# A change to a kernel

A Trainium2 kernel in Tile for eight cores. Each change is traced through the code before it is run; then its result is given, and at the end why.

## The inputs

From the reference program:

~~~python
D_MODEL = 1024
BATCH = 1
SEQ = 512
DEPTH = 1
N_MIXERS = 4
N_HEADS_PER_MIXER = 4
N_HEADS_TOTAL = N_MIXERS * N_HEADS_PER_MIXER
HEAD_DIM = D_MODEL // N_HEADS_TOTAL
GROUP_W = N_HEADS_PER_MIXER * HEAD_DIM
MIX_WIDTH = N_MIXERS * GROUP_W
PROJ_W = 12 * GROUP_W + N_HEADS_PER_MIXER
DIL_PATTERNS = ((128, 1), (512, 4), (2048, 16))
DIFF_DIM = HEAD_DIM // 2
MOBA_BLOCK = 256
MOBA_TOPK = 3
Q_BLOCK = 128
N_BUCKETS = 32
MAX_DISTANCE = 2048
N_BIAS_HEADS = 3 * N_HEADS_PER_MIXER
N_GROUPS = 4
EXPERTS_PER_GROUP = 8
N_EXPERTS = N_GROUPS * EXPERTS_PER_GROUP
TOP_K_INNER = 2
D_EXPERT = D_MODEL // 4
RMS_EPS = 1e-6
NEG_INF = -1e30
kernel_name = "hybrid_dilated_diff_moba_fox_hmoe"
_drawn_inputs = setup_float32
def setup_float32(seed: int = 0) -> dict:
    key = jax.random.key(0)
    ks = jax.random.split(key, 21)
    f32 = jnp.float32
    def nrm(k, shape, scale):
        return jax.random.normal(k, shape, f32) * scale
    return {
        "x": nrm(ks[0], (BATCH, SEQ, D_MODEL), 1.0),
        "rel_bias": nrm(ks[1], (N_BUCKETS, N_BIAS_HEADS), 0.5),
        "ln1": 1.0 + nrm(ks[2], (DEPTH, D_MODEL), 0.02),
        "w_in": nrm(ks[3], (DEPTH, D_MODEL, PROJ_W), D_MODEL ** -0.5),
        "w_out": nrm(ks[4], (DEPTH, MIX_WIDTH, D_MODEL), MIX_WIDTH ** -0.5),
        "lam_q1": nrm(ks[5], (DEPTH, DIFF_DIM), 0.1),
        "lam_k1": nrm(ks[6], (DEPTH, DIFF_DIM), 0.1),
        "lam_q2": nrm(ks[7], (DEPTH, DIFF_DIM), 0.1),
        "lam_k2": nrm(ks[8], (DEPTH, DIFF_DIM), 0.1),
        "subln_g": 1.0 + nrm(ks[9], (DEPTH, HEAD_DIM), 0.02),
        "b_forget": 2.0 + nrm(ks[10], (DEPTH, N_HEADS_PER_MIXER), 0.1),
        "ln2": 1.0 + nrm(ks[11], (DEPTH, D_MODEL), 0.02),
        "w_group": nrm(ks[12], (DEPTH, D_MODEL, N_GROUPS), D_MODEL ** -0.5),
        "b_group": nrm(ks[13], (DEPTH, N_GROUPS), 0.01),
        "w_expert": nrm(ks[14], (DEPTH, D_MODEL, N_EXPERTS), D_MODEL ** -0.5),
        "b_expert": nrm(ks[15], (DEPTH, N_GROUPS, EXPERTS_PER_GROUP), 0.01),
        "w_gate": nrm(ks[16], (DEPTH, N_EXPERTS, D_MODEL, D_EXPERT), D_MODEL ** -0.5),
        "w_up": nrm(ks[17], (DEPTH, N_EXPERTS, D_MODEL, D_EXPERT), D_MODEL ** -0.5),
        "w_down": nrm(ks[18], (DEPTH, N_EXPERTS, D_EXPERT, D_MODEL), D_EXPERT ** -0.5),
        "ln_f": 1.0 + nrm(ks[19], (D_MODEL,), 0.02),
    }
def setup_float32(seed=0):
    import zlib
    import numpy as np
    out = dict(_drawn_inputs(seed))
    spreads = {}
    factors = {'lam_q2': 4.813,
     'lam_k2': 5.969,
     'subln_g': 3.496,
     'b_forget': 25.424,
     'b_group': 27.539,
     'b_expert': 7.411,
     'ln_f': 8.024,
     'ln2': 2.823}
    for name, (base, spread) in spreads.items():
        noise = np.random.default_rng([zlib.crc32(name.encode()), seed]).standard_normal(out[name].shape)
        drawn = base * np.exp(spread * noise) if base else spread * noise
        out[name] = __import__('jax').numpy.asarray(drawn.astype(out[name].dtype))
    for name, factor in factors.items():
        out[name] = (out[name] * factor).astype(out[name].dtype)
    return out
def setup_inputs():
    return {k: jnp.asarray(v).astype(jnp.bfloat16) for k, v in setup_float32(0).items()}
~~~

## The kernel

This version passes the check below.

~~~python
import math
import ml_dtypes
import numpy as np
import concourse.bass as bass
from concourse import mybir
F32 = mybir.dt.float32
F16 = mybir.dt.float16
BF16 = mybir.dt.bfloat16
U32 = mybir.dt.uint32
ALU = mybir.AluOpType
ACT = mybir.ActivationFunctionType
AX = mybir.AxisListType
ET = mybir.EngineType
D = 1024
NTOK = 512
CAP = 64
EPC = 4
EPS = 1e-6
DEP = mybir.DependencyInfo(mybir.DependencyClass.Sync, mybir.DependencyReason.DATA)
GROUPS = [list(range(8))]
EIGHT = ("core_a", "core_b", "hbm")
def input_shard_spec():
    return {
        "w_gate": (None, EIGHT, None, None),
        "w_up": (None, EIGHT, None, None),
        "w_down": (None, EIGHT, None, None),
    }
def _bucket(dist):
    d = np.maximum(dist, 0)
    df = np.maximum(d, 1).astype(np.float32)
    large = 16 + (np.log(df / np.float32(16)).astype(np.float32)
                  / np.float32(math.log(2048 / 16)) * np.float32(16)).astype(np.int32)
    large = np.minimum(large, 31)
    return np.where(d < 16, d, large)
def _constants():
    eye = np.eye(128)
    p = np.arange(128)
    c16 = np.concatenate([
        eye,
        eye[::-1],
        np.triu(np.ones((128, 128)), 1),
        (p[:, None] % 32 == p[None, :] % 32).astype(np.float64),
        np.broadcast_to(np.arange(1, 65), (128, 64)),
        np.broadcast_to(np.arange(32), (128, 32)),
    ], axis=1).astype(np.float16)
    d = 511 - np.arange(640)
    oh = np.zeros((34, 640), np.float32)
    oh[_bucket(d), np.arange(640)] = 1.0
    oh[:32, d < 0] = 0.0
    oh[32] = np.where(d < 0, -60000.0, 0.0)
    n = (d <= 128).astype(np.float64) + (d % 4 == 0) + (d % 16 == 0)
    oh[33] = np.where(d >= 0, np.log(np.maximum(n, 1.0)), 0.0)
    oh[33] = np.where((d >= 0) & (n == 0), -60000.0, oh[33])
    fl = np.zeros((2, 128, 8), np.float32)
    for mp in range(2):
        fl[mp, :, 0] = 0.125
        if mp:
            fl[mp, 64:96, 0] = 32.0 ** -0.5
            fl[mp, 96:128, 0] = 0.0
            fl[mp, 96:128, 1] = 32.0 ** -0.5
        fl[mp, :, 2] = mp
        fl[mp, :, 3] = -mp
        fl[mp, 0:32, 4] = 1 - mp
        fl[mp, 32, 4] = 1
        fl[mp, 33, 4] = 1 - mp
        fl[mp, 0:33, 5] = 1
        fl[mp, :, 6] = -0.5 * mp
    return c16, oh.astype(np.float16), fl
def kernel(tc, ins, outs):
    nc = tc.nc
    pe, dve, act, pool, sp = nc.tensor, nc.vector, nc.scalar, nc.gpsimd, nc.sync
    c16_np, oh_np, fl_np = _constants()
    c16_d = nc.inline_tensor(c16_np, "c16_const")
    idb_d = nc.inline_tensor(np.eye(128).astype(ml_dtypes.bfloat16), "idb_const")
    oh_d = nc.inline_tensor(oh_np, "oh_const")
    fl_d = nc.inline_tensor(fl_np, "fl_const")
    gscr = nc.dram_tensor("gscr", [2, 640], F16)
    pid = nc.partition_id()
    hd = pid // 2
    mp = pid % 2
    mixer = (3 * mp, 2 - mp)
    x_in = ins["x"][0]
    w_in = ins["w_in"][0]
    with tc.sbuf_pool(name="per", bufs=1) as per, tc.sbuf_pool(name="wk", bufs=3) as wk:
        def T(shape, dt, name):
            return per.tile(shape, dt, name=name)
        warm = T([128, 512], BF16, "warm")
        dve.memset(warm[:], 0.0)
        x_sb = T([128, 4, D], BF16, "x_sb")
        wqk = T([128, 2, 8, 128], BF16, "wqk")
        wv = T([128, 8, 130], BF16, "wv")
        wo = T([128, 8, D], BF16, "wo")
        wgu = T([128, EPC, 8, 512], BF16, "wgu")
        wd = T([128, EPC, 2, D], BF16, "wd")
        c16 = T([128, 608], F16, "c16")
        lnr = T([8, 128], BF16, "lnr")
        lnr2 = T([8, 128], BF16, "lnr2")
        oh = T([34, 640], F16, "oh")
        rbb = T([34, 2, 1], BF16, "rbb")
        fl = T([128, 8], F32, "fl")
        lamt = T([128, 4, 32], BF16, "lamt")
        gsub = T([128, 64], BF16, "gsub")
        bfg = T([128, 1], BF16, "bfg")
        wr_b = T([128, 8, 36], BF16, "wr_b")
        brt = T([64, 36], BF16, "brt")
        lnf = T([128, 256], BF16, "lnf")
        xo = [T([128, 256], BF16, f"xo{g}") for g in range(2)]
        tb = T([128, 2, 512], F16, "tb")
        gp_sb = T([2, 640], F16, "gp_sb")
        identb = T([128, 128], BF16, "identb")
        identf = T([128, 128], F32, "identf")
        onesf = T([128, 128], F32, "onesf")
        ones16 = T([128, 128], F16, "ones16")
        uf = T([128, 128], F32, "uf")
        blkf = T([128, 128], F32, "blkf")
        mhalf = T([128, 4], F32, "mhalf")
        one_t = T([128, 1], F32, "one_t")
        dummy = T([128, 1], F32, "dummy")
        qT = T([128, NTOK], F16, "qT")
        q2 = T([128, NTOK], F16, "q2")
        kT = T([128, NTOK], F16, "kT")
        v_sb = T([128, 4, 128], F16, "v_sb")
        zt = T([128, 4], F32, "zt")
        lnT = T([128, 16], F32, "lnT")
        wr = T([128, 8, 36], F32, "wr")
        crow = T([2, NTOK], F16, "crow")
        xg = T([128, 8, NTOK], F16, "xg")
        rstd = T([128, 4], F32, "rstd")
        rstdb = T([128, NTOK], F32, "rstdb")
        rbl = T([34, 2], F16, "rbl")
        gv = T([128, 64], F32, "gv")
        lp = T([128, 2, 32], F32, "lp")
        ls = T([128, 2], F32, "ls")
        le = T([128, 2], F32, "le")
        nlam = T([128, 1], F32, "nlam")
        ident16, anti16, su16, blk16 = (c16[:, 128 * i:128 * i + 128] for i in range(4))
        iota64, iota32 = c16[:, 512:576], c16[:, 576:608]
        wsrc = w_in[:, 0:3072].rearrange("(k p) (m t h c) -> m t h p k c", p=128, m=4, t=3, h=4)
        wosrc = ins["w_out"][0].rearrange("(m h d) n -> m d h n", m=4, h=4)
        rbv = ins["rel_bias"].rearrange("b (m h) -> b m h", h=4)
        xov = x_in.rearrange("(c S p) (q f) -> S c p q f", c=4, S=8, q=4)
        dve.memset(rbb[:], 1.0)
        dve.memset(mhalf[:], -0.5)
        dve.memset(one_t[:], 1.0)
        with tc.psum_pool(name="ps1", bufs=1, reuse_waits="tile") as ps1, \
                tc.manual_schedule(engines={ET.SP, ET.Pool, ET.PE, ET.Activation}):
            for i in range(4):
                sp.dma_start(out=x_sb[:, :, 256 * i:256 * i + 256],
                             in_=x_in[:, 256 * i:256 * i + 256].rearrange("(m p) d -> p m d", p=128))
            for t in (2, 1, 0):
                for s in range(2):
                    dst = wv[:, :, 64 * s:64 * s + 64] if t == 2 else wqk[:, t, :, 64 * s:64 * s + 64]
                    sp.dma_start(out=dst, in_=wsrc[bass.ds(mixer[s], 1), t, bass.ds(hd, 1)].rearrange(
                        "a b p k c -> p (a b k) c"))
            act.dma_start(out=identb[:], in_=idb_d[:, :])
            act.dma_start(out=lnr[:], in_=ins["ln1"][0].rearrange("(k p) -> k p", p=128))
            act.dma_start(out=fl[:], in_=fl_d[bass.ds(mp, 1)].rearrange("o p c -> p (o c)"))
            act.dma_start(out=rbb[0:32, 0, :], in_=rbv[:, 0, bass.ds(hd, 1)], allow_slow_non_contiguous=True)
            act.dma_start(out=rbb[0:32, 1, :],
                          in_=rbv[:, bass.ds(2 - mp, 1), bass.ds(hd, 1)].rearrange("b m h -> b (m h)"),
                          allow_slow_non_contiguous=True)
            act.activation(dummy[:], one_t[:], ACT.Exp)
            pool.dma_start(out=oh[:], in_=oh_d[:, :])
            pool.dma_start(out=c16[:], in_=c16_d[:, :])
            pool.dma_start(out=wv[:, :, 128:129],
                           in_=w_in[:, bass.ds(3072 + hd, 1)].rearrange("(k p) o -> p k o", p=128),
                           allow_slow_non_contiguous=True)
            pool.dma_start(out=bfg[:], in_=ins["b_forget"][0:1, bass.ds(hd, 1)].broadcast_to([128, 1]))
            pool.dma_start(out=lnr2[:], in_=ins["ln2"][0].rearrange("(k p) -> k p", p=128))
            pool.memset(onesf[:], 1.0)
            pool.memset(ones16[:], 1.0)
            pool.tensor_copy(identf[:], identb[:])
            wps = ps1.tile([128, 512], F32, name="wps", tag="xt", bufs=2)
            for _ in range(7):
                pe.matmul(wps[:], lhsT=warm[:, 0:128], rhs=warm[:], start=True, stop=True)
            def transposes(k):
                xt = ps1.tile([128, NTOK], BF16, name="xt", tag="xt", bufs=2)
                for m in range(4):
                    pe.transpose(xt[:, m * 128:(m + 1) * 128], x_sb[:, m, k * 128:(k + 1) * 128], identb[:])
                dve.tensor_scalar(xg[:, k, :], xt[:], lnT[:, k:k + 1], None, ALU.mult)
            def ln_row(src, o):
                lnp = ps1.tile([128, 8], BF16, name="lnp", tag="msc", bufs=1)
                pe.transpose(lnp[:], src[:], identb[0:8, 0:8])
                dve.tensor_copy(lnT[:, o:o + 8], lnp[:])
            ln_row(lnr, 0)
            for k in range(4):
                transposes(k)
            dve.tensor_tensor(rbl[:], rbb[:, :, 0], fl[0:34, 4:6], ALU.mult)
            for (a, b) in ((0, 512), (512, 640)):
                gp = ps1.tile([2, 512], F32, name="gp", tag="msc", bufs=1)
                pe.matmul(gp[:, 0:b - a], lhsT=rbl[:], rhs=oh[:, a:b], start=True, stop=True)
                dve.tensor_copy(gp_sb[:, a:b], gp[:, 0:b - a])
            pool.dma_start(out=gscr[:, :], in_=gp_sb[:])
            sp.dma_start(out=tb[:], in_=bass.AP(gscr, 0, [[1, 128], [640, 2], [1, 512]]))
            for m in range(2):
                for s in range(2):
                    msrc = (0, 2) if m == 0 else (3, 1)
                    sp.dma_start(out=wo[64 * s:64 * s + 64, m::2, :], in_=wosrc[msrc[s]])
            for k in range(4, 8):
                transposes(k)
            ssq = T([128, 2, 4], F32, "ssq")
            for h in range(2):
                for m in range(4):
                    junk = wk.tile([128, 512], BF16, name="junk")
                    act.activation(junk[:], x_sb[:, m, 512 * h:512 * h + 512], ACT.Square,
                                   accum_out=ssq[:, h, m:m + 1])
            msq = T([128, 4], F32, "msq")
            pool.tensor_tensor(msq[:], ssq[:, 0], ssq[:, 1], ALU.add)
            pool.tensor_scalar(msq[:], msq[:], 1.0 / D, EPS, ALU.mult, ALU.add)
            pool.tensor_tensor(rstd[:], msq[:], mhalf[:], ALU.pow)
            pool.tensor_tensor(uf[:], su16, ident16, ALU.add)
            for i, nm in enumerate(("lam_q1", "lam_k1", "lam_q2", "lam_k2")):
                pool.dma_start(out=lamt[:, i, :], in_=ins[nm][0:1, :].broadcast_to([128, 32]))
            pool.dma_start(out=gsub[:], in_=ins["subln_g"][0:1, :].broadcast_to([128, 64]))
            pool.tensor_copy(blkf[:], blk16)
            pool.dma_start(out=wr_b[:, :, 0:4], in_=ins["w_group"][0].rearrange("(k p) e -> p k e", p=128))
            pool.dma_start(out=wr_b[:, :, 4:36], in_=ins["w_expert"][0].rearrange("(k p) e -> p k e", p=128))
            pool.tensor_tensor(lp[:], lamt[:, 0::2, :], lamt[:, 1::2, :], ALU.mult)
            pool.tensor_scalar(gv[:], gsub[:], 6.4, -1.0, ALU.mult, ALU.add)
            pool.tensor_scalar(gv[:], gv[:], fl[:, 2:3], 1.0, ALU.mult, ALU.add)
            pool.dma_start(out=brt[:, 0:4], in_=ins["b_group"][0:1, :].broadcast_to([64, 4]))
            pool.dma_start(out=brt[:, 4:36], in_=ins["b_expert"].rearrange("o g e -> o (g e)").broadcast_to([64, 32]))
            vps = [ps1.tile([128, 2, 129], F32, name=f"vp{i}") for i in range(2)]
            for m in range(4):
                for k in range(8):
                    pe.matmul(vps[m // 2][:, m % 2, :], lhsT=xg[:, k, m * 128:(m + 1) * 128], rhs=wv[:, k, 0:129],
                              start=k == 0, stop=k == 7)
            kp = ps1.tile([128, NTOK], F32, name="kp")
            qp = ps1.tile([128, NTOK], F32, name="qp")
            for k in range(8):
                pe.matmul(kp[:], lhsT=wqk[:, 1, k, :], rhs=xg[:, k, :], start=k == 0, stop=k == 7)
            for m in range(4):
                dve.tensor_scalar(zt[:, m:m + 1], vps[m // 2][:, m % 2, 128:129], rstd[:, m:m + 1], None, ALU.mult)
            zb = T([128, 4], F32, "zb")
            dve.tensor_scalar(zb[:], zt[:], bfg[:], None, ALU.add)
            zn = T([128, 4], F32, "zn")
            dve.scalar_tensor_tensor(zn[:], zb[:], -1.0, zb[:], ALU.mult, ALU.min)
            ze = T([128, 4], F32, "ze")
            act.activation(ze[:], zn[:], ACT.Exp)
            zl = T([128, 4], F32, "zl")
            act.activation(zl[:], ze[:], ACT.Ln, bias=one_t[:])
            lf = T([128, 4], F32, "lf")
            dve.scalar_tensor_tensor(lf[:], zb[:], 0.0, zl[:], ALU.min, ALU.subtract)
            rb_ps = ps1.tile([128, NTOK], F32, name="rb_ps", tag="xt", bufs=2)
            for m in range(4):
                dg = wk.tile([128, 128], F32, name="dg", bufs=4)
                dve.tensor_scalar(dg[:], identf[:], rstd[:, m:m + 1], None, ALU.mult)
                pe.matmul(rb_ps[:, m * 128:(m + 1) * 128], lhsT=onesf[:], rhs=dg[:], start=True, stop=True)
            act.copy(rstdb[:], rb_ps[:])
            dve.tensor_tensor(kT[:], kp[:], rstdb[:], ALU.mult)
            for k in range(8):
                pe.matmul(qp[:], lhsT=wqk[:, 0, k, :], rhs=xg[:, k, :], start=k == 0, stop=k == 7)
            dve.scalar_tensor_tensor(qT[:], qp[:], fl[:, 0:1], rstdb[:], ALU.mult, ALU.mult)
            dve.scalar_tensor_tensor(q2[64:128, :], qp[64:128, :], fl[64:128, 1:2], rstdb[64:128, :],
                                     ALU.mult, ALU.mult)
            dve.tensor_reduce(ls[:], lp[:], AX.X, ALU.add)
            act.activation(le[:], ls[:], ACT.Exp)
            dve.scalar_tensor_tensor(nlam[:], le[:, 1:2], 0.2, le[:, 0:1], ALU.subtract, ALU.subtract)
            dve.tensor_scalar(nlam[:], nlam[:], fl[:, 2:3], None, ALU.mult)
            for m in range(4):
                act.activation(v_sb[:, m], vps[m // 2][:, m % 2, 0:128], ACT.Copy, scale=rstd[:, m:m + 1])
            cp = ps1.tile([128, 4], F32, name="cp", tag="msc", bufs=1)
            pe.matmul(cp[:], lhsT=uf[:], rhs=lf[:], start=True, stop=False)
            for c in range(3):
                pe.matmul(cp[:, c + 1:4], lhsT=onesf[:], rhs=lf[:, c:c + 1].to_broadcast([128, 3 - c]),
                          start=False, stop=c == 2)
            nc_sb = T([128, 4], F32, "nc_sb")
            dve.tensor_scalar(nc_sb[:], cp[:], fl[:, 3:4], None, ALU.mult)
            chl = T([128, 4, 2], F16, "chl")
            dve.tensor_copy(chl[:, :, 0], nc_sb[:])
            dve.tensor_tensor(chl[:, :, 1], nc_sb[:], chl[:, :, 0], ALU.subtract)
            crp = ps1.tile([2, NTOK], F32, name="crp", tag="msc", bufs=1)
            for m in range(4):
                pe.matmul(crp[:, m * 128:(m + 1) * 128], lhsT=chl[:, m, :], rhs=ident16, start=True, stop=True)
            dve.tensor_copy(crow[:], crp[:])
            ln_row(lnr2, 8)
            pool.tensor_tensor(wr[:], wr_b[:], lnT[:, 8:16].unsqueeze(2).to_broadcast([128, 8, 36]), ALU.mult)
        with tc.manual_schedule(engines={ET.SP}):
            for g in (1, 0):
                for q in range(4):
                    sp.dma_start(out=xo[g][32 * q:32 * q + 32, :],
                                 in_=xov[bass.ds(pid, 1), 2 * g:2 * g + 2, :, q, :].rearrange("o c p f -> (o c) p f"))
            for q in range(4):
                sp.dma_start(out=lnf[32 * q:32 * q + 32, :],
                             in_=ins["ln_f"][256 * q:256 * q + 256].rearrange("(o d) -> o d", o=1).broadcast_to([32, 256]))
            big = []
            for e in range(EPC):
                for h in range(2):
                    for (i, nm) in enumerate(("w_gate", "w_up")):
                        big.append((wgu[:, e, 4 * h:4 * h + 4, 256 * i:256 * i + 256],
                                    ins[nm][0, e, 512 * h:512 * h + 512].rearrange("(k p) f -> p k f", p=128)))
            for e in range(EPC):
                for h in range(2):
                    big.append((wd[:, e, h, :], ins["w_down"][0, e, 128 * h:128 * h + 128, :]))
            queue = []
            for (o_, i_) in big:
                d_ = sp.dma_start(out=o_, in_=i_)
                queue.append(d_)
                if len(queue) > 4:
                    tc.add_manual_dep(d_.ins, queue[-5].ins.name, DEP)
        oT = [T([128, 8, 2, 16], F16, f"oT{g}") for g in range(2)]
        oR = [T([128, 8, 2, 16], F16, f"oR{g}") for g in range(2)]
        h2 = [T([128, 256], BF16, f"h2{g}") for g in range(2)]
        hall = [T([128, 4, 2, 256], BF16, f"hall{g}") for g in range(2)]
        comb = T([64, 32], F32, "comb")
        cw = T([128, 4, 4], F32, "cw")
        part = [T([128, 4, 2, 256], BF16, f"part{g}") for g in range(2)]
        red = [T([128, 8, 256], BF16, f"red{g}") for g in range(2)]
        of = [T([128, 256], BF16, f"of{g}") for g in range(2)]
        fin = [T([128, 4, 2, 256], BF16, f"fin{g}") for g in range(2)]
        shared = [t[:] for t in oR + hall + [cw] + red + fin]
        with tc.collective(replica_groups=GROUPS, shared_outs=shared, sems=9) as cc:
            sems = iter(cc.sems)
            def exchange(out, in_, **kw):
                sem = next(sems)
                inc = cc.remote_dma_broadcast_einops(out[:], in_[:], remote_sem=sem, **kw)
                cc.wait_inc(sem, inc, acquire=[out[:]])
            with tc.psum_pool(name="ps2", bufs=1, reuse_waits="tile") as ps2, \
                    tc.manual_schedule(engines={ET.PE, ET.Activation, ET.DVE}):
                units = [(ib, kind) for ib in (3, 2, 1, 0) for kind in ("y1", "y2", "x")]
                st = {}
                def score(ib, kind):
                    nk = 128 * (ib + 1)
                    slot = 0 if kind == "x" else 1
                    lo = 64 * slot
                    q = q2 if kind == "y2" else qT
                    s = ps2.tile([128, 512], F32, name="s", tag="s", bufs=4)
                    pe.matmul(s[:, 0:nk], lhsT=anti16, rhs=tb[:, slot, 384 - 128 * ib:512], start=True, stop=False)
                    if slot == 0:
                        pe.matmul(s[:, 0:nk], lhsT=ones16[0:2, :], rhs=crow[:, 0:nk], start=False, stop=False)
                    pe.matmul(s[:, 0:nk], lhsT=q[lo:lo + 64, 128 * ib:128 * ib + 128], rhs=kT[lo:lo + 64, 0:nk],
                              start=False, stop=True)
                    nm = wk.tile([128, 1], F32, name="nm", bufs=6)
                    dve.tensor_reduce(nm[:], s[:, 0:nk], AX.X, ALU.max, negate=True)
                    p = wk.tile([128, 512], F16, name="p", bufs=6)
                    l = wk.tile([128, 1], F32, name="l", bufs=8)
                    act.activation(p[:, 0:nk], s[:, 0:nk], ACT.Exp, bias=nm[:], accum_out=l[:])
                    st[ib, kind] = (p, l)
                def y_weights(ib):
                    (p1, l1), (p2, l2) = st[ib, "y1"], st[ib, "y2"]
                    rl2 = wk.tile([128, 1], F32, name="rl2")
                    dve.reciprocal(rl2[:], l2[:])
                    be = wk.tile([128, 1], F32, name="be")
                    dve.scalar_tensor_tensor(be[:], l1[:], nlam[:], rl2[:], ALU.mult, ALU.mult)
                    dgb = wk.tile([128, 128], F16, name="dgb")
                    dve.tensor_scalar(dgb[:], ident16, be[:], None, ALU.mult)
                    rl = wk.tile([128, 1], F32, name="rl")
                    dve.reciprocal(rl[:], l1[:])
                    pt = ps2.tile([128, 4, 128], F32, name="pt", tag="pt", bufs=2)
                    for m in range(ib + 1):
                        sl = slice(m * 128, m * 128 + 128)
                        pe.matmul(pt[:, m, :], lhsT=p1[:, sl], rhs=ident16, start=True, stop=False)
                        pe.matmul(pt[:, m, :], lhsT=p2[:, sl], rhs=dgb[:], start=False, stop=True)
                    st[ib, "yt"] = (pt, rl)
                def pv(ib, slot, pt, eng):
                    nb = ib + 1
                    pT = wk.tile([128, 4, 128], F16, name="pT", bufs=4)
                    (dve.tensor_copy if eng is dve else act.copy)(pT[:, 0:nb, :], pt[:, 0:nb, :])
                    o = ps2.tile([128, 64], F32, name="o", tag="o", bufs=2)
                    for m in range(nb):
                        pe.matmul(o[:], lhsT=pT[:, m, :], rhs=v_sb[:, m, 64 * slot:64 * slot + 64],
                                  start=m == 0, stop=m == nb - 1)
                    return o
                def y_values(ib):
                    pt, rl = st[ib, "yt"]
                    o = pv(ib, 1, pt, dve)
                    st[ib, "yo"] = (o, rl)
                def x_weights(ib):
                    p, l = st[ib, "x"]
                    rl = wk.tile([128, 1], F32, name="rlx")
                    dve.reciprocal(rl[:], l[:])
                    pt = ps2.tile([128, 4, 128], F16, name="pth", tag="pt", bufs=2)
                    for m in range(ib + 1):
                        pe.transpose(pt[:, m, :], p[:, m * 128:(m + 1) * 128], ident16)
                    st[ib, "xt"] = (pt, rl)
                def x_values(ib):
                    pt, rl = st[ib, "xt"]
                    st[ib, "xo"] = (pv(ib, 0, pt, act), rl)
                def y_post(ib):
                    o, rl = st[ib, "yo"]
                    o_sb = wk.tile([128, 128], F16, name="o_sb", bufs=2)
                    st[ib, "osb"] = o_sb
                    osq = wk.tile([128, 64], F32, name="osq")
                    oss = wk.tile([128, 1], F32, name="oss")
                    act.activation(osq[:], o[:], ACT.Square, scale=rl[:], accum_out=oss[:])
                    om = wk.tile([128, 1], F32, name="om")
                    pool.tensor_scalar(om[:], oss[:], 64 * EPS, None, ALU.add)
                    pool.tensor_tensor(om[:], om[:], fl[:, 6:7], ALU.pow)
                    of_ = wk.tile([128, 1], F32, name="of_")
                    pool.tensor_tensor(of_[:], om[:], rl[:], ALU.mult)
                    st[ib, "of"] = of_
                def x_post(ib):
                    o, rl = st[ib, "xo"]
                    o_sb = st[ib, "osb"]
                    act.activation(o_sb[:, 0:64], o[:], ACT.Copy, scale=rl[:])
                    yo, _ = st[ib, "yo"]
                    dve.scalar_tensor_tensor(o_sb[:, 64:128], yo[:], st[ib, "of"][:], gv[:], ALU.mult, ALU.mult)
                    ot = ps2.tile([128, 128], F16, name="ot", tag="pt", bufs=2)
                    pe.transpose(ot[:], o_sb[:], ident16)
                    dve.tensor_copy(oT[ib // 2][:, :, ib % 2, :], ot[:].rearrange("p (S j) -> p S j", S=8))
                    if ib % 2 == 0:
                        exchange(oR[ib // 2], oT[ib // 2], rearrange="R p S c j -> S p R c j")
                for i in range(4 + 1):
                    ib = 3 - i
                    if i < 4:
                        score(ib, "y1")
                    if i > 0:
                        y_values(ib + 1)
                        x_weights(ib + 1)
                    if i < 4:
                        score(ib, "y2")
                    if i > 0:
                        x_values(ib + 1)
                        y_post(ib + 1)
                    if i < 4:
                        score(ib, "x")
                        y_weights(ib)
                    if i > 0:
                        x_post(ib + 1)
            x2 = [T([128, 256], F32, f"x2{g}") for g in range(2)]
            with tc.psum_pool(name="ps3", bufs=1, reuse_waits="tile") as ps3:
                tot = ps3.tile([128, 2], F32, name="tot")
                tot64 = ps3.tile([64, 1], F32, name="tot64")
                xtp = ps3.tile([128, 2, 2, 128], F32, name="xtp")
                x2T = T([128, 2, 2, 128], F32, "x2T")
                lgp = ps3.tile([64, 36], F32, name="lgp")
                for g in (1, 0):
                    xp = ps3.tile([128, 256], F32, name=f"xp{g}")
                    orr = oR[g]
                    for q in range(4):
                        pe.matmul(xp[32 * q:32 * q + 32, :], lhsT=identb[:, 32 * q:32 * q + 32], rhs=xo[g][:],
                                  start=True, stop=False, skip_group_check=True)
                    for r in range(8):
                        for q in range(4):
                            pe.matmul(xp[32 * q:32 * q + 32, :], lhsT=orr[:, r].rearrange("p c j -> p (c j)"),
                                      rhs=wo[:, r, 256 * q:256 * q + 256], start=False, stop=r == 7,
                                      skip_group_check=True)
                    junk2 = wk.tile([128, 256], BF16, name="junk2")
                    ss = wk.tile([128, 1], F32, name="ss")
                    act.activation(junk2[:], xp[:], ACT.Square, accum_out=ss[:])
                    dve.tensor_copy(x2[g][:], xp[:])
                    pe.matmul(tot[:, g:g + 1], lhsT=blkf[:], rhs=ss[:], start=True, stop=True)
                    pe.matmul(tot64[32 * g:32 * g + 32, :], lhsT=blkf[:, 0:32], rhs=ss[:], start=True, stop=True,
                              skip_group_check=True)
                    ms = wk.tile([128, 1], F32, name="ms")
                    dve.tensor_scalar(ms[:], tot[:, g:g + 1], 1.0 / D, EPS, ALU.mult, ALU.add)
                    r2 = wk.tile([128, 1], F32, name="r2")
                    pool.tensor_tensor(r2[:], ms[:], mhalf[0:128, 0:1], ALU.pow)
                    dve.tensor_scalar(h2[g][:], x2[g][:], r2[:], None, ALU.mult)
                    exchange(hall[g], h2[g], repeat="R (q c p) f -> S (R p) q c f", sizes={"q": 4, "c": 2, "p": 16})
                    for j in range(2):
                        pe.transpose(xtp[:, g, j, :], x2[g][:, 128 * j:128 * j + 128], identf[:])
                    dve.tensor_copy(x2T[:, g], xtp[:, g])
                    for q in range(4):
                        for j in range(2):
                            pe.matmul(lgp[32 * g:32 * g + 32, :], lhsT=x2T[:, g, j, 32 * q:32 * q + 32],
                                      rhs=wr[:, 2 * q + j, :], start=q == 0 and j == 0, stop=q == 3 and j == 1,
                                      skip_group_check=True)
                ms64 = T([64, 1], F32, "ms64")
                dve.tensor_scalar(ms64[:], tot64[:], 1.0 / D, EPS, ALU.mult, ALU.add)
                r64 = T([64, 1], F32, "r64")
                pool.tensor_tensor(r64[:], ms64[:], mhalf[0:64, 0:1], ALU.pow)
                glp = T([64, 8], F32, "glp")
                dve.memset(glp[:], -3.0e38)
                dve.scalar_tensor_tensor(glp[:, 0:4], lgp[:, 0:4], r64[:], brt[:, 0:4], ALU.mult, ALU.add)
                ea = T([64, 4, 8], F32, "ea")
                dve.scalar_tensor_tensor(ea[:].rearrange("p g e -> p (g e)"), lgp[:, 4:36], r64[:], brt[:, 4:36],
                                         ALU.mult, ALU.add)
                gm = T([64, 8], F32, "gm")
                dve.max(gm[:], glp[:])
                gi = T([64, 8], U32, "gi")
                dve.max_index(gi[:], gm[:], glp[:])
                ngm = T([64, 1], F32, "ngm")
                dve.tensor_scalar(ngm[:], gm[:, 0:1], -1.0, None, ALU.mult)
                gex = T([64, 4], F32, "gex")
                gsum = T([64, 1], F32, "gsum")
                act.activation(gex[:], glp[:, 0:4], ACT.Exp, bias=ngm[:], accum_out=gsum[:])
                gif = T([64, 1], F32, "gif")
                dve.tensor_copy(gif[:], gi[:, 0:1])
                ohg = T([64, 4], F32, "ohg")
                dve.tensor_scalar(ohg[:], iota32[0:64, 0:4], gif[:], None, ALU.is_equal)
                etm = T([64, 8, 4], F32, "etm")
                dve.tensor_tensor(etm[:], ea[:].rearrange("p g e -> p e g"),
                                  ohg[:].unsqueeze(1).to_broadcast([64, 8, 4]), ALU.mult)
                es = T([64, 8], F32, "es")
                dve.tensor_reduce(es[:], etm[:], AX.X, ALU.add)
                em = T([64, 8], F32, "em")
                dve.max(em[:], es[:])
                ei = T([64, 8], U32, "ei")
                dve.max_index(ei[:], em[:], es[:])
                e2d = T([64, 1], F32, "e2d")
                dve.tensor_tensor(e2d[:], em[:, 1:2], em[:, 0:1], ALU.subtract)
                e2 = T([64, 1], F32, "e2")
                act.activation(e2[:], e2d[:], ACT.Exp)
                junk4 = T([64, 1], F32, "junk4")
                act.activation(junk4[:], e2[:], ACT.Silu)
                den = T([64, 1], F32, "den")
                dve.scalar_tensor_tensor(den[:], e2[:], 1.0, gsum[:], ALU.add, ALU.mult)
                w1 = T([64, 1], F32, "w1")
                dve.reciprocal(w1[:], den[:])
                w2 = T([64, 1], F32, "w2")
                dve.tensor_tensor(w2[:], e2[:], w1[:], ALU.mult)
                eif = T([64, 2], F32, "eif")
                dve.tensor_copy(eif[:], ei[:, 0:2])
                gid = T([64, 2], F32, "gid")
                dve.scalar_tensor_tensor(gid[:], gif[:].to_broadcast([64, 2]), 8.0, eif[:], ALU.mult, ALU.add)
                c2 = T([64, 32], F32, "c2")
                dve.tensor_scalar(comb[:], iota32[0:64], gid[:, 0:1], w1[:], ALU.is_equal, ALU.mult)
                dve.tensor_scalar(c2[:], iota32[0:64], gid[:, 1:2], w2[:], ALU.is_equal, ALU.mult)
                dve.tensor_tensor(comb[:], comb[:], c2[:], ALU.add)
                exchange(cw, comb, rearrange="R (c p) (S e) -> S (R p) c e", sizes={"p": 16})
            y_sb = T([128, 2, D], BF16, "y_sb")
            ct = T([128, 2, 4, 128], BF16, "ct")
            with tc.psum_pool(name="ps4", bufs=1, reuse_waits="tile") as ps4:
                mask = T([128, 4, 4], F16, "mask")
                dve.tensor_scalar(mask[:], cw[:], 0.0, None, ALU.is_gt)
                pp = ps4.tile([128, 16], F32, name="pp", tag="a", bufs=3)
                pe.matmul(pp[:], lhsT=su16, rhs=mask[:].rearrange("p c e -> p (c e)"), start=True, stop=False)
                for c in range(3):
                    pe.matmul(pp[:, 4 * (c + 1):16], lhsT=ones16[:],
                              rhs=mask[:, c:c + 1, :].to_broadcast([128, 3 - c, 4]), start=False, stop=c == 2)
                posm = T([128, 16], F32, "posm")
                dve.scalar_tensor_tensor(posm[:], pp[:], 1.0, mask[:].rearrange("p c e -> p (c e)"),
                                         ALU.add, ALU.mult)
                sel = T([128, 4, EPC, CAP], BF16, "sel")
                for c in range(4):
                    dve.tensor_tensor(sel[:, c], iota64.unsqueeze(1).to_broadcast([128, EPC, CAP]),
                                      posm[:, 4 * c:4 * c + 4].unsqueeze(2).to_broadcast([128, EPC, CAP]),
                                      ALU.is_equal)
                sw = T([128, 4, EPC, CAP], BF16, "sw")
                for c in range(4):
                    pool.tensor_tensor(sw[:, c], sel[:, c], cw[:, c].unsqueeze(2).to_broadcast([128, EPC, CAP]),
                                       ALU.mult)
                xs = T([128, 8, EPC * CAP], BF16, "xs")
                for k in range(8):
                    xps = ps4.tile([128, EPC * CAP], F32, name="xps", tag="a", bufs=3)
                    for c in (2, 3, 0, 1):
                        pe.matmul(xps[:], lhsT=hall[c // 2][:, k // 2, c % 2, 128 * (k % 2):128 * (k % 2) + 128],
                                  rhs=sel[:, c].rearrange("p e s -> p (e s)"), start=c == 2, stop=c == 1)
                    if k % 2 == 0:
                        dve.tensor_scalar(xs[:, k, :], xps[:], lnT[:, 8 + k:9 + k], None, ALU.mult)
                    else:
                        act.activation(xs[:, k, :], xps[:], ACT.Copy, scale=lnT[:, 8 + k:9 + k])
                for pr in range(2):
                    gu = ps4.tile([128, 512], F32, name="gu", tag="gu", bufs=2)
                    for k in range(8):
                        for e in range(2):
                            lo = 64 * e
                            pe.matmul(gu[lo:lo + 64, :], lhsT=xs[:, k, 128 * pr + lo:128 * pr + lo + 64],
                                      rhs=wgu[:, 2 * pr + e, k, :], start=k == 0, stop=k == 7,
                                      skip_group_check=True)
                    sg = wk.tile([128, 256], F32, name="sg")
                    act.activation(sg[:], gu[:, 0:256], ACT.Silu)
                    hid = wk.tile([128, 256], BF16, name="hid")
                    dve.tensor_tensor(hid[:], sg[:], gu[:, 256:512], ALU.mult)
                    ht = ps4.tile([128, 2, 128], BF16, name="ht", tag="a", bufs=3)
                    for f in range(2):
                        pe.transpose(ht[:, f, :], hid[:, 128 * f:128 * f + 128], identb[:])
                    hT = wk.tile([128, 2, 128], BF16, name="hT")
                    dve.tensor_copy(hT[:], ht[:])
                    yps = [ps4.tile([128, 512], F32, name="yps", tag="y", bufs=2) for _ in range(2)]
                    for i in range(2):
                        for f in range(2):
                            for e in range(2):
                                lo = 64 * e
                                pe.matmul(yps[i][lo:lo + 64, :], lhsT=hT[:, f, lo:lo + 64],
                                          rhs=wd[:, 2 * pr + e, f, 512 * i:512 * i + 512],
                                          start=f == 0, stop=f == 1, skip_group_check=True)
                        if i == 0:
                            dve.tensor_copy(y_sb[:, pr, 0:512], yps[0][:])
                        else:
                            act.copy(y_sb[:, pr, 512:1024], yps[1][:])
                ctp = ps4.tile([128, 2, 4, 128], BF16, name="ctp", tag="a", bufs=3)
                for pr in range(2):
                    for c in range(4):
                        pe.transpose(ctp[:, pr, c, :], sw[:, c, 2 * pr:2 * pr + 2, :].rearrange("p e s -> p (e s)"),
                                     identb[:])
                dve.tensor_copy(ct[:], ctp[:])
            with tc.psum_pool(name="ps5", bufs=1, reuse_waits="tile") as ps5:
                for g in (1, 0):
                    for cj in range(2):
                        for i in range(2):
                            rp = ps5.tile([128, 512], F32, name="rp", tag="rp", bufs=4)
                            for pr in range(2):
                                pe.matmul(rp[:], lhsT=ct[:, pr, 2 * g + cj, :],
                                          rhs=y_sb[:, pr, 512 * i:512 * i + 512], start=pr == 0, stop=pr == 1)
                            if i == 0:
                                dve.tensor_copy(part[g][:, 0:2, cj, :], rp[:].rearrange("p (q f) -> p q f", q=2))
                            else:
                                act.copy(part[g][:, 2:4, cj, :], rp[:].rearrange("p (q f) -> p q f", q=2))
                    exchange(red[g], part[g], rearrange="R (S p) q c f -> S (q c p) R f", sizes={"p": 16})
                tot3 = ps5.tile([128, 2], F32, name="tot3")
                for g in (1, 0):
                    fp = ps5.tile([128, 256], F32, name=f"fp{g}")
                    for r in range(8):
                        pe.matmul(fp[:], lhsT=identb[:], rhs=red[g][:, r, :], start=r == 0, stop=r == 7)
                    x3 = wk.tile([128, 256], F32, name="x3")
                    dve.tensor_tensor(x3[:], fp[:], x2[g][:], ALU.add)
                    junk3 = wk.tile([128, 256], BF16, name="junk3")
                    s3 = wk.tile([128, 1], F32, name="s3")
                    act.activation(junk3[:], x3[:], ACT.Square, accum_out=s3[:])
                    pe.matmul(tot3[:, g:g + 1], lhsT=blkf[:], rhs=s3[:], start=True, stop=True)
                    m3 = wk.tile([128, 1], F32, name="m3")
                    dve.tensor_scalar(m3[:], tot3[:, g:g + 1], 1.0 / D, EPS, ALU.mult, ALU.add)
                    r3 = wk.tile([128, 1], F32, name="r3")
                    pool.tensor_tensor(r3[:], m3[:], mhalf[0:128, 0:1], ALU.pow)
                    dve.scalar_tensor_tensor(of[g][:], x3[:], r3[:], lnf[:], ALU.mult, ALU.mult)
                    exchange(fin[g], of[g], repeat="R (q c p) f -> S (R p) q c f", sizes={"q": 4, "c": 2, "p": 16})
                    for c in range(2):
                        eng = sp if c else act
                        r0 = 256 * g + 128 * c
                        eng.dma_start(out=outs[0][0][r0:r0 + 128, :].rearrange("t (q f) -> t q f", q=4),
                                      in_=fin[g][:, :, c, :])
~~~

## The check

Each version is built for the chip and then run in the instruction-level simulator with its race detector on. The run must end, and the outputs must be finite and agree with the reference within bounds. A version can fail by a data race, a semaphore race, a deadlock, NaN or inf, wrong values, a read of memory that it has not written, or a refusal by the build. The simulator fills memory that was never written with NaN and refuses most reads of bytes that still belong to an earlier tile. Tile gives a tile its slot at its first write; tiles of one tag take their slots in the order in which the code first writes them, while other ready work may be reordered; a deadlock over slots is found when the kernel is built.

## Change 1, to the kernel above

~~~diff
--- before.py
+++ after.py
@@ -167,6 +167,9 @@
                            allow_slow_non_contiguous=True)
             pool.dma_start(out=bfg[:], in_=ins["b_forget"][0:1, bass.ds(hd, 1)].broadcast_to([128, 1]))
             pool.dma_start(out=lnr2[:], in_=ins["ln2"][0].rearrange("(k p) -> k p", p=128))
+            for i, nm in enumerate(("lam_q1", "lam_k1", "lam_q2", "lam_k2")):
+                pool.dma_start(out=lamt[:, i, :], in_=ins[nm][0:1, :].broadcast_to([128, 32]))
+            pool.dma_start(out=gsub[:], in_=ins["subln_g"][0:1, :].broadcast_to([128, 64]))
             pool.memset(onesf[:], 1.0)
             pool.memset(ones16[:], 1.0)
             pool.tensor_copy(identf[:], identb[:])
@@ -209,9 +212,6 @@
             pool.tensor_scalar(msq[:], msq[:], 1.0 / D, EPS, ALU.mult, ALU.add)
             pool.tensor_tensor(rstd[:], msq[:], mhalf[:], ALU.pow)
             pool.tensor_tensor(uf[:], su16, ident16, ALU.add)
-            for i, nm in enumerate(("lam_q1", "lam_k1", "lam_q2", "lam_k2")):
-                pool.dma_start(out=lamt[:, i, :], in_=ins[nm][0:1, :].broadcast_to([128, 32]))
-            pool.dma_start(out=gsub[:], in_=ins["subln_g"][0:1, :].broadcast_to([128, 64]))
             pool.tensor_copy(blkf[:], blk16)
             pool.dma_start(out=wr_b[:, :, 0:4], in_=ins["w_group"][0].rearrange("(k p) e -> p k e", p=128))
             pool.dma_start(out=wr_b[:, :, 4:36], in_=ins["w_expert"][0].rearrange("(k p) e -> p k e", p=128))
@@ -231,6 +231,8 @@
                 pe.matmul(kp[:], lhsT=wqk[:, 1, k, :], rhs=xg[:, k, :], start=k == 0, stop=k == 7)
             for m in range(4):
                 dve.tensor_scalar(zt[:, m:m + 1], vps[m // 2][:, m % 2, 128:129], rstd[:, m:m + 1], None, ALU.mult)
+            for m in range(4):
+                act.activation(v_sb[:, m], vps[m // 2][:, m % 2, 0:128], ACT.Copy, scale=rstd[:, m:m + 1])
             zb = T([128, 4], F32, "zb")
             dve.tensor_scalar(zb[:], zt[:], bfg[:], None, ALU.add)
             zn = T([128, 4], F32, "zn")
@@ -250,30 +252,28 @@
             dve.tensor_tensor(kT[:], kp[:], rstdb[:], ALU.mult)
             for k in range(8):
                 pe.matmul(qp[:], lhsT=wqk[:, 0, k, :], rhs=xg[:, k, :], start=k == 0, stop=k == 7)
-            dve.scalar_tensor_tensor(qT[:], qp[:], fl[:, 0:1], rstdb[:], ALU.mult, ALU.mult)
-            dve.scalar_tensor_tensor(q2[64:128, :], qp[64:128, :], fl[64:128, 1:2], rstdb[64:128, :],
-                                     ALU.mult, ALU.mult)
+                if k == 5:
+                    cp = ps1.tile([128, 4], F32, name="cp", tag="msc", bufs=1)
+                    pe.matmul(cp[:], lhsT=uf[:], rhs=lf[:], start=True, stop=False)
+                    for c in range(3):
+                        pe.matmul(cp[:, c + 1:4], lhsT=onesf[:], rhs=lf[:, c:c + 1].to_broadcast([128, 3 - c]),
+                                  start=False, stop=c == 2)
+            for h in (1, 0):
+                sl = slice(256 * h, 256 * h + 256)
+                dve.scalar_tensor_tensor(qT[:, sl], qp[:, sl], fl[:, 0:1], rstdb[:, sl], ALU.mult, ALU.mult)
+                dve.scalar_tensor_tensor(q2[64:128, sl], qp[64:128, sl], fl[64:128, 1:2], rstdb[64:128, sl],
+                                         ALU.mult, ALU.mult)
+                if h == 1:
+                    nc_sb = T([128, 4], F32, "nc_sb")
+                    dve.tensor_scalar(nc_sb[:], cp[:], fl[:, 3:4], None, ALU.mult)
+                    chl = T([128, 4, 2], F16, "chl")
+                    dve.tensor_copy(chl[:, :, 0], nc_sb[:])
+                    dve.tensor_tensor(chl[:, :, 1], nc_sb[:], chl[:, :, 0], ALU.subtract)
+            ln_row(lnr2, 8)
             dve.tensor_reduce(ls[:], lp[:], AX.X, ALU.add)
             act.activation(le[:], ls[:], ACT.Exp)
             dve.scalar_tensor_tensor(nlam[:], le[:, 1:2], 0.2, le[:, 0:1], ALU.subtract, ALU.subtract)
             dve.tensor_scalar(nlam[:], nlam[:], fl[:, 2:3], None, ALU.mult)
-            for m in range(4):
-                act.activation(v_sb[:, m], vps[m // 2][:, m % 2, 0:128], ACT.Copy, scale=rstd[:, m:m + 1])
-            cp = ps1.tile([128, 4], F32, name="cp", tag="msc", bufs=1)
-            pe.matmul(cp[:], lhsT=uf[:], rhs=lf[:], start=True, stop=False)
-            for c in range(3):
-                pe.matmul(cp[:, c + 1:4], lhsT=onesf[:], rhs=lf[:, c:c + 1].to_broadcast([128, 3 - c]),
-                          start=False, stop=c == 2)
-            nc_sb = T([128, 4], F32, "nc_sb")
-            dve.tensor_scalar(nc_sb[:], cp[:], fl[:, 3:4], None, ALU.mult)
-            chl = T([128, 4, 2], F16, "chl")
-            dve.tensor_copy(chl[:, :, 0], nc_sb[:])
-            dve.tensor_tensor(chl[:, :, 1], nc_sb[:], chl[:, :, 0], ALU.subtract)
-            crp = ps1.tile([2, NTOK], F32, name="crp", tag="msc", bufs=1)
-            for m in range(4):
-                pe.matmul(crp[:, m * 128:(m + 1) * 128], lhsT=chl[:, m, :], rhs=ident16, start=True, stop=True)
-            dve.tensor_copy(crow[:], crp[:])
-            ln_row(lnr2, 8)
             pool.tensor_tensor(wr[:], wr_b[:], lnT[:, 8:16].unsqueeze(2).to_broadcast([128, 8, 36]), ALU.mult)
         with tc.manual_schedule(engines={ET.SP}):
             for g in (1, 0):
@@ -319,6 +319,7 @@
                     tc.manual_schedule(engines={ET.PE, ET.Activation, ET.DVE}):
                 units = [(ib, kind) for ib in (3, 2, 1, 0) for kind in ("y1", "y2", "x")]
                 st = {}
+                ob = ps2.tile([128, 4, 64], F32, name="ob")
                 def score(ib, kind):
                     nk = 128 * (ib + 1)
                     slot = 0 if kind == "x" else 1
@@ -332,20 +333,23 @@
                               start=False, stop=True)
                     nm = wk.tile([128, 1], F32, name="nm", bufs=6)
                     dve.tensor_reduce(nm[:], s[:, 0:nk], AX.X, ALU.max, negate=True)
-                    p = wk.tile([128, 512], F16, name="p", bufs=6)
-                    l = wk.tile([128, 1], F32, name="l", bufs=8)
+                    p = wk.tile([128, 512], F16, name="p", bufs=8)
+                    l = wk.tile([128, 1], F32, name="l", bufs=12)
                     act.activation(p[:, 0:nk], s[:, 0:nk], ACT.Exp, bias=nm[:], accum_out=l[:])
                     st[ib, kind] = (p, l)
-                def y_weights(ib):
+                def y_beta(ib):
                     (p1, l1), (p2, l2) = st[ib, "y1"], st[ib, "y2"]
                     rl2 = wk.tile([128, 1], F32, name="rl2")
                     dve.reciprocal(rl2[:], l2[:])
+                    rl = wk.tile([128, 1], F32, name="rl", bufs=4)
+                    dve.reciprocal(rl[:], l1[:])
                     be = wk.tile([128, 1], F32, name="be")
                     dve.scalar_tensor_tensor(be[:], l1[:], nlam[:], rl2[:], ALU.mult, ALU.mult)
                     dgb = wk.tile([128, 128], F16, name="dgb")
                     dve.tensor_scalar(dgb[:], ident16, be[:], None, ALU.mult)
-                    rl = wk.tile([128, 1], F32, name="rl")
-                    dve.reciprocal(rl[:], l1[:])
+                    st[ib, "yb"] = (p1, p2, dgb, rl)
+                def y_weights(ib):
+                    p1, p2, dgb, rl = st[ib, "yb"]
                     pt = ps2.tile([128, 4, 128], F32, name="pt", tag="pt", bufs=2)
                     for m in range(ib + 1):
                         sl = slice(m * 128, m * 128 + 128)
@@ -356,9 +360,9 @@
                     nb = ib + 1
                     pT = wk.tile([128, 4, 128], F16, name="pT", bufs=4)
                     (dve.tensor_copy if eng is dve else act.copy)(pT[:, 0:nb, :], pt[:, 0:nb, :])
-                    o = ps2.tile([128, 64], F32, name="o", tag="o", bufs=2)
+                    o = ob[:, 2 * (ib % 2) + slot, :]
                     for m in range(nb):
-                        pe.matmul(o[:], lhsT=pT[:, m, :], rhs=v_sb[:, m, 64 * slot:64 * slot + 64],
+                        pe.matmul(o, lhsT=pT[:, m, :], rhs=v_sb[:, m, 64 * slot:64 * slot + 64],
                                   start=m == 0, stop=m == nb - 1)
                     return o
                 def y_values(ib):
@@ -367,7 +371,7 @@
                     st[ib, "yo"] = (o, rl)
                 def x_weights(ib):
                     p, l = st[ib, "x"]
-                    rl = wk.tile([128, 1], F32, name="rlx")
+                    rl = wk.tile([128, 1], F32, name="rlx", bufs=4)
                     dve.reciprocal(rl[:], l[:])
                     pt = ps2.tile([128, 4, 128], F16, name="pth", tag="pt", bufs=2)
                     for m in range(ib + 1):
@@ -382,7 +386,7 @@
                     st[ib, "osb"] = o_sb
                     osq = wk.tile([128, 64], F32, name="osq")
                     oss = wk.tile([128, 1], F32, name="oss")
-                    act.activation(osq[:], o[:], ACT.Square, scale=rl[:], accum_out=oss[:])
+                    act.activation(osq[:], o, ACT.Square, scale=rl[:], accum_out=oss[:])
                     om = wk.tile([128, 1], F32, name="om")
                     pool.tensor_scalar(om[:], oss[:], 64 * EPS, None, ALU.add)
                     pool.tensor_tensor(om[:], om[:], fl[:, 6:7], ALU.pow)
@@ -392,31 +396,43 @@
                 def x_post(ib):
                     o, rl = st[ib, "xo"]
                     o_sb = st[ib, "osb"]
-                    act.activation(o_sb[:, 0:64], o[:], ACT.Copy, scale=rl[:])
+                    act.activation(o_sb[:, 0:64], o, ACT.Copy, scale=rl[:])
                     yo, _ = st[ib, "yo"]
-                    dve.scalar_tensor_tensor(o_sb[:, 64:128], yo[:], st[ib, "of"][:], gv[:], ALU.mult, ALU.mult)
+                    dve.scalar_tensor_tensor(o_sb[:, 64:128], yo, st[ib, "of"][:], gv[:], ALU.mult, ALU.mult)
                     ot = ps2.tile([128, 128], F16, name="ot", tag="pt", bufs=2)
                     pe.transpose(ot[:], o_sb[:], ident16)
                     dve.tensor_copy(oT[ib // 2][:, :, ib % 2, :], ot[:].rearrange("p (S j) -> p S j", S=8))
                     if ib % 2 == 0:
                         exchange(oR[ib // 2], oT[ib // 2], rearrange="R p S c j -> S p R c j")
-                for i in range(4 + 1):
+                fz = ps2.tile([128, 512], F32, name="fz")
+                def fill(n):
+                    pe.matmul(fz[:, 0:n], lhsT=warm[:, 0:128], rhs=warm[:, 0:n], start=True, stop=True)
+                for i in range(6):
                     ib = 3 - i
                     if i < 4:
                         score(ib, "y1")
-                    if i > 0:
-                        y_values(ib + 1)
-                        x_weights(ib + 1)
+                    if i >= 2:
+                        y_values(ib + 2)
+                        x_values(ib + 2)
+                        y_post(ib + 2)
                     if i < 4:
                         score(ib, "y2")
-                    if i > 0:
-                        x_values(ib + 1)
-                        y_post(ib + 1)
+                        if i == 0:
+                            crp = ps2.tile([2, NTOK], F32, name="crp", tag="pt", bufs=2)
+                            for m in range(4):
+                                pe.matmul(crp[:, m * 128:(m + 1) * 128], lhsT=chl[:, m, :], rhs=ident16, start=True, stop=True)
+                            dve.tensor_copy(crow[:], crp[:])
+                    if 1 <= i < 5:
+                        y_beta(ib + 1)
+                    if i >= 2:
+                        x_post(ib + 2)
                     if i < 4:
                         score(ib, "x")
-                        y_weights(ib)
-                    if i > 0:
-                        x_post(ib + 1)
+                    if 1 <= i < 5:
+                        y_weights(ib + 1)
+                        x_weights(ib + 1)
+                    if i < 2:
+                        fill(512)
             x2 = [T([128, 256], F32, f"x2{g}") for g in range(2)]
             with tc.psum_pool(name="ps3", bufs=1, reuse_waits="tile") as ps3:
                 tot = ps3.tile([128, 2], F32, name="tot")
~~~

### Trace

1. The diff in order.
   - Four `lamt` loads and the `gsub` load move up the Pool queue.
   - The four `v_sb` copies move on Activation to just after `zt`. They read `vps` and `rstd`.
   - The `cp` matmuls (tag `msc`) go inside the `qp` loop after k=5. `qT`/`q2` are made in halves, with `nc_sb`/`chl` between them. `ln_row(lnr2, 8)` moves up, and `crp` leaves `ps1`.
   - `ob` [128,4,64] F32 replaces tag `o`. `p` goes to 8 buffers, `l` to 12, `rl` and `rlx` to 4.
   - `y_weights` splits off `y_beta`.
   - `fz` and `fill` are added. The loop becomes six trips with a lag of two, and `crp` takes tag `pt`.

2. Pool. Does an earlier load overtake a use? `lamt` and `gsub` are persistent tiles whose only writers are these loads. Their readers, `lp` and `gv`, come later on Pool and keep their data dependencies. `uf` and `blkf` still follow `c16`.

3. `v_sb` on Activation. The inputs are `vps`, finished by PE before `kp` is begun, and `rstd`, made by Pool from `ssq`. The squares that fill `ssq` are earlier on Activation, so no loop forms. Formerly these copies came after `ze`, which follows the DVE reads in `zt`. Now ACT and DVE may both be ready to read one `vps` bank. The Trainium skill's PSUM page counts read against read on a bank and quadrant as a collision. Tile's tracker serializes any same-bank pair of two engines within a tensor, and `vps[0]` is one tensor, so the pair is ordered.

4. `cp` inside the `qp` group. Does `start=True` on `cp` destroy the partial sum of `qp`? The skill's PSUM page limits the clear to the output's own 2 KiB bank. Banks in `ps1`: `xt` 2, `msc` 1, `vp0`, `vp1`, `kp`, `qp`, total 7, all separate. `qp` continues at k=6 with its bits set.
   Can PE stall for ever at `cp`? It needs `lf`, which follows `zt`, `zb`, `zn`, `ze`, `zl`. None of these reads `qp`. `msc` was last used by the second `gp`, already copied to `gp_sb`. After `cp` comes `lnp`, whose slot needs only the `nc_sb` read, and that read needs only `cp` and `fl`. DVE is not manual in this block.

5. Halves of `qT`. h=1 covers 256:512 and h=0 covers 0:256, so together all 512 columns are written. `q2[64:128]` gets the same halves, and `score` reads q at `lo=64` for y2. `chl` is set in the h=1 trip and is a persistent tile, so it survives `ps1`.

6. `crp` in `ps2`. First write: PE at i=0, after both y scores. Then `crow` is copied on DVE, then `score(3, "x")` reads `crow`. DVE order is nm(y1), nm(y2), `crow`, nm(x); PE order is y1, y2, `crp`, x. The two orders agree. The y scores have slot 1 and never read `crow`.

7. Banks in `ps2`: `s` 4, `pt` 2, `ob` 1 (1024 bytes), `fz` 1 (2048 bytes), total 8 of 8. `crp` is 2048 bytes and fits its `pt` slot.

8. Loop by hand, tag `pt` with two slots.
   - i=0: `crp` (#0).
   - i=1: pt(3) (#1), pth(3) (#2, slot of #0, freed by the `crow` copy).
   - i=2: both `pT` copies run in `y_values(3)` and `x_values(3)`, then ot(3) (#3, slot of #1, freed), pt(2) (#4, slot of #2, freed), pth(2) (#5, slot of #3, freed by the `oT` copy in `x_post(3)`).
   - i=3 and i=4 repeat this. i=5 makes only ot(0), after both copies for 0.
   Every release precedes the next first write in program order on all three manual engines.

9. SBUF rotation. The `p` order is y1,y2,x of 3, then 2, then 1, then 0. Number 8 is x(1) at i=2 and takes y1(3)'s slot, read last in `y_weights(3)` at i=1. Number 11, x(0) at i=3, takes y1(2), read at i=2. `l` has 12 tiles for 12 slots; `rl` and `rlx` have 4 for 4. `dgb` and `rl2` have 3 slots: the fourth, at i=4, replaces ib=3's, read at i=1. `of_`(0) at i=5 replaces `of_`(3), read at i=2. `o_sb` is first written in `x_post`, one trip apart, and o_sb(1) needs o_sb(3)'s transpose of i=2. Growth is about 2 KiB for `p` plus some small pads.

10. `ob`. For ib=3: y at index 3, x at index 2. For ib=2: 1 and 0. For ib=1: 3 and 2 again. At i=4 `y_values(1)` overwrites index 3, whose last reader is DVE in `x_post(3)` at i=2; a tracked dependency. Does the x group's `start=True` harm y? The y group has ended by then, since all its matmuls precede on PE, and only bits are cleared, not data. Each later group starts anew with `m == 0`.
   Collisions: PE writes index 2 or 0 while ACT squares the y column, or ACT copies x while DVE scales y. All lie in one bank of the single tensor `ob`, so the same serialization applies to every such pair. Ordering follows program order, adding delay but no cycle.

11. Operands. `o` is now an access pattern of 64 F32 columns, used without `[:]` in all four places. `scalar_tensor_tensor` on `yo` has one PSUM tensor, `gv` being SBUF. Pool touches only `oss`, `om`, `fl`, `rl`, none in PSUM.

12. `fill(512)` at i=0 and 1 reads `warm`, set by the first memset and never changed, and writes `fz`, which nobody reads. Its bank belongs to nothing else in `ps2`.

13. Indices at the edges. i=1 gives `y_beta(3)`; i=4 gives `y_beta(0)` and `x_weights(0)`; i=5 gives `y_values(0)`. Each ib passes each stage once. `exchange` fires for ib=2 at i=3 and ib=0 at i=5, the same order of semaphores, after both halves of `oT[g]` are written.

14. Weighing. The riskiest new access is the shared `ob` bank, where PE, ACT and DVE meet; the single tensor under Tile's bank tracking and the closed, sequential groups cover it. Slot turnover in `pt` and `p` closes by count. The forecast is a pass, with residual doubt about same-bank reads.

Verdict before the run: it passes the check (chance of passing: 88 in 100).

### Result

The version passed the check.

## Why change 1 passed

A near version deadlocked:

~~~text
concourse.bass_interp.DeadlockException: Deadlock detected!
Tile ot_623 (needed by I-624, InstMatmult from kernel.py::403) is waiting for a slot of tag 'pt' of pool 'ps2' (bufs=2); all of that tag's slots are held by pt_608, pth_617.
If the tiles on a line above must be live at the same time, raise bufs= for their tag or give some of them another tag.
Core 0, ins I-625, InstTensorCopy from kernel.py::404 deadlocked waiting for instruction I-624, InstMatmult from kernel.py::403 to complete in instruction I-625
Core 0, ins I-627, InstMatmult from kernel.py::329 deadlocked waiting for instruction I-624, InstMatmult from kernel.py::403 to start in instruction I-627
[cut]
~~~

From that version to this one:

~~~diff
--- before.py
+++ after.py
@@ -425,4 +425,6 @@
                     if 1 <= i < 5:
                         y_beta(ib + 1)
+                    if i >= 2:
+                        x_post(ib + 2)
                     if i < 4:
                         score(ib, "x")
@@ -430,6 +432,4 @@
                         y_weights(ib + 1)
                         x_weights(ib + 1)
-                    if i >= 2:
-                        x_post(ib + 2)
                     if i < 2:
                         fill(512)
~~~

The place most likely to break is tag `pt` in `ps2`: two slots, shared by `crp`, `pt`, `pth` and `ot`. With the lag of two, `y_weights` and `x_weights` fill both slots at the end of a trip, and `y_values` and `x_values` empty them in the next. A tile of that tag can be first written only when a slot is free, and PE, DVE and Activation run in the written order.

In the passing version `x_post(ib + 2)` stands before `score(ib, "x")` and the two weight stages. At i=2, `ot` of block 3 takes the slot freed by the `pT` copy of `pt`; `pt` of block 2 takes the one freed by the copy of `pth`; `pth` of block 2 takes `ot`'s, freed by `dve.tensor_copy(oT[ib // 2]...`.

The near version calls `x_post` after the weights. There `pt` and `pth` of the next block hold both slots, and their readers come one trip later, behind `ot` on the manual queues. The message says this: "all of that tag's slots are held by pt_608, pth_617", with `ot_623` waiting, and I-627, a PE matmul, queued behind I-624. This is i=2: line 329 is the first matmul of `score`, and i=2 is the only trip of the near version whose `x_post` is followed by a `score`. The deciding rule, slot at first write within ordered queues, comes from the check's text and the message.

The trace in hindsight. The forecast was right. Step 8 decided it: it places `ot` before the next `pt` and `pth` in each trip and names the copies that free each slot, which is the order the near version breaks. Its slot numbers recount correctly, as do the eight banks of step 7 and the rotations of `p` and `l` in step 9. One sentence of step 11 is incomplete: in `y_post` Pool touches not only `oss`, `om`, `fl` and `rl` but also writes `of_`; that tile comes from `wk` in SBUF, so the conclusion that Pool touches no PSUM stands. The pass settles the doubt about PE, ACT and DVE meeting in the `ob` bank for the simulator only; a run on the chip was not run. Steps 3 and 10 rest there on Tile's same-bank serialization within a tensor.

To carry over. When a software pipeline in manually ordered queues is deepened, list the first writes of each shared tag in program order and check that the last reader of the tile whose slot is taken stands earlier on its queue than anything that waits for the new tile.
